# A change to a kernel

A Trainium2 kernel in Tile for eight cores. Each change is traced through the code before it is run; then its result is given, and at the end why.

## The inputs

From the reference program:

~~~python
D_MODEL = 1024
BATCH = 1
SEQ = 512
DEPTH = 1
CHUNK = 64
MIX_WIDTH = D_MODEL
HEAD_DIM = 64
ATTN_WIDTH = MIX_WIDTH // 2
RWKV_WIDTH = MIX_WIDTH - ATTN_WIDTH
ATTN_Q_HEADS = ATTN_WIDTH // HEAD_DIM
ATTN_KV_HEADS = 2
ATTN_GROUP = ATTN_Q_HEADS // ATTN_KV_HEADS
WINDOW = 128
WINDOW_CHUNKS = WINDOW // CHUNK
ROPE_THETA = 10000.0
RWKV_HEADS = RWKV_WIDTH // HEAD_DIM
RWKV_N = HEAD_DIM
D_DECAY_LORA = 32
D_AAA_LORA = 32
D_GATE_LORA = 96
D_FF = 2816
NORM_EPS = 1e-5
RWKV_GN_EPS = 64e-5
MASK_VALUE = -1e30
Q_COLS = ATTN_Q_HEADS * HEAD_DIM
KV_COLS = ATTN_KV_HEADS * HEAD_DIM
ATTN_COLS = Q_COLS + 2 * KV_COLS
RWKV_R_END = RWKV_WIDTH
RWKV_K_END = 2 * RWKV_WIDTH
RWKV_V_END = 3 * RWKV_WIDTH
RWKV_W_END = RWKV_V_END + D_DECAY_LORA
RWKV_A_END = RWKV_W_END + D_AAA_LORA
RWKV_COLS = RWKV_A_END + D_GATE_LORA
IN_COLS = ATTN_COLS + RWKV_COLS
kernel_name = "hymba_swa_sink_rwkv7_macaron"
~~~

The reference program's inputs, by name, type and shape, before any split over the cores:

~~~text
x: bfloat16 [1, 512, 1024]
ffn1_norm: bfloat16 [1024]
ffn1_w_gate: bfloat16 [1024, 2816]
ffn1_w_up: bfloat16 [1024, 2816]
ffn1_w_down: bfloat16 [2816, 1024]
mix_norm: bfloat16 [1024]
w_in: bfloat16 [1024, 2464]
attn_sinks: bfloat16 [8]
rwkv_shift_mu: bfloat16 [1696]
rwkv_w0: bfloat16 [512]
rwkv_w2: bfloat16 [32, 512]
rwkv_a0: bfloat16 [512]
rwkv_a2: bfloat16 [32, 512]
rwkv_g2: bfloat16 [96, 512]
rwkv_k_k: bfloat16 [512]
rwkv_k_a: bfloat16 [512]
rwkv_r_k: bfloat16 [8, 64]
rwkv_ln_w: bfloat16 [512]
rwkv_ln_b: bfloat16 [512]
w_out: bfloat16 [1024, 1024]
ffn2_norm: bfloat16 [1024]
ffn2_w_gate: bfloat16 [1024, 2816]
ffn2_w_up: bfloat16 [1024, 2816]
ffn2_w_down: bfloat16 [2816, 1024]
final_norm: bfloat16 [1024]
~~~

## The kernel

This version passes the check below. Parts that the changes do not touch are left out, as marked.

~~~python
import math
from contextlib import ExitStack
import ml_dtypes
import numpy as np
import concourse.bass as bass
from concourse import mybir
BF = mybir.dt.bfloat16
F32 = mybir.dt.float32
I32 = mybir.dt.int32
ALU = mybir.AluOpType
ACTF = mybir.ActivationFunctionType
AX = ("core_a", "core_b", "hbm")
GROUPS = [list(range(8))]
D = 1024
FF = 352
MT = ((0, 128), (128, 128), (256, 96))
CDEC = 0.5 * math.exp(-0.5)
MAGIC = 1597463007.0
ORDER = (
    "f10*18 f11*2 f10*3 f11*4 f10*3 f11 f10*9 f11 f10*4 f11 f10*3 f11*3 f10*3 f11*4 f10*3 f11*2 n0 f11*3 "
    "n0 setup n0 setup*4 m0 f11*6 n0*3 f11 n0 f11 n0 f11*6 n0*3 f11*3 n0*4 f11*7 m0*2 f11*3 m0*5 n1 m0*2 "
    "g0 m0 n1 m0*2 n1 m0*6 g0*2 n1*3 m0 t0*2 g0 m0 g0 m0*2 t0*2 m0 n1*3 m0*2 n1 g0 n1 m0 n1 g0*3 m0*2 "
    "v0*2 m0*2 n1*3 m0*2 v0 m0 t0*2 v0*3 m0 v0*2 m0*5 t0 m0 w0*2 m0 load2*2 m1*2 t0*2 m0*3 m1*2 m0 m1*4 "
    "m0 m1 u0 m1 t0 m0*3 m1*3 g1 u0 m1*2 m0 m1*5 m0*2 w0 t0 m0 m1 t0*4 m0 w0 m1 w0 g1 t1*2 g1 m0 m1 m0 m1 "
    "w0 m1 g1 m0*3 t0 t1*2 w0 m0 w0*2 m0 m1*2 t0 t1*2 u0 m0 m1 m0 m1*2 t0 u0 m0*3 m1 m0*2 g1 m0 m1*2 m0 "
    "m1 m0*5 t0 m1 u0 m0 g1 m1 t0 m0 m1*3 u0 g1 m0*3 w1*2 u1 m1 g1*2 u0 t1 m0 u0 m0 m1 u1 t1*2 t0 w1 u0*2 "
    "m1 w1 m0*2 w1 m0*3 w1 t1 w1 t1 m0 t1*2 w1*2 m1 m0*4 u0 m1 u1 t1*2 t0*2 m1 m0*3 u0 m1 m0 u1 m1*2 m0 "
    "m1*6 m0 u1 u0*2 m1 m0 m1 u0 u1 m0*2 u0 m0 m1 t1 m1 u0*2 u1 m0*3 t1 m1 u1 q0 m0*2 m1*2 t1 q0*2 u1*3 "
    "m0 t1 m1 u1 m1 t1 m0*5 u1*2 m1 t1 u1 m1 t1*2 m0*4 m1*3 u1 m0*2 t1 m1 u1*2 m1 m0 t1*2 m0*3 m1*5 t0 "
    "m1*2 t0*2 m0 m1*2 m0*3 m1*3 t0 m1*4 t0*2 m1*3 o0*2 m1 v1*2 o0*3 m1*4 v1 o0*3 m1*3 v1 o0 m1 q1 m1 v1 "
    "o0*3 m1 q1*2 o0 m1 v1*3 o0*2 m1*3 o0*3 m1*3 o0 t1 m1*6 o0*2 m1*3 t1*2 m1 b0 m1*5 b0 m1*4 b0*4 o1*2 "
    "b0*2 o1*3 b0*2 o1 b0 o1*2 b0*4 o1*11 f20*2 o1*2 b1 f20*2 b1*5 f20 b1*6 f20 b1*3 f20*15 f21*2 f20*4 "
    "f21*2 f20*2 f21*6 f20 f21*2 f20*2 f21*6 f20*4 f21*2 f20*3 f21*7 f20 f21*3 f20*2 y0 f21*4 y0*5 f21*3 "
    "y0*3 f21 y0 f21*2 y1 y0*4 y1 y0 y1*4 y0*2 y1 y0 y1*11 y0*2 y1*2 "
)
def input_shard_spec():
    return {
        "ffn1_w_gate": (None, AX),
        "ffn1_w_up": (None, AX),
        "ffn1_w_down": (AX, None),
        "ffn2_w_gate": (None, AX),
        "ffn2_w_up": (None, AX),
        "ffn2_w_down": (AX, None),
        "attn_sinks": (AX,),
        "rwkv_w0": (AX,),
        "rwkv_w2": (None, AX),
        "rwkv_a0": (AX,),
        "rwkv_a2": (None, AX),
        "rwkv_g2": (None, AX),
        "rwkv_k_k": (AX,),
        "rwkv_k_a": (AX,),
        "rwkv_r_k": (AX, None),
        "rwkv_ln_w": (AX,),
        "rwkv_ln_b": (AX,),
    }
def _consts():
    p = np.arange(128)
    ident = np.eye(128, dtype=np.float32)
    sel = (p[:, None] % 16 == np.arange(16)[None, :]).astype(np.float32)
    same = (p[:, None] // 64) == (p[None, :] // 64)
    strict = ((p[:, None] < p[None, :]) & same).astype(np.float32)
    incl = ((p[:, None] <= p[None, :]) & same).astype(np.float32)
# ... lines 63 to 75 left out
    cf = cs.astype(np.float32)
    return ident.astype(ml_dtypes.bfloat16), cb.astype(ml_dtypes.bfloat16), cf
def kernel(tc, ins, outs):
    nc = tc.nc
    V, S, T, P, SY = nc.vector, nc.scalar, nc.tensor, nc.gpsimd, nc.sync
# ... lines 81 to 89 left out
    ) as pp:
        def wt(shape, dt, name, tag=None):
            return wp.tile(shape, dt, name=name, tag=tag or name)
        def st(shape, dt, name, bufs=2):
            return ap.tile(shape, dt, name=name, tag=name, bufs=bufs)
        def pmm(shape=(128, 512), dt=F32):
            return pp.tile(list(shape), dt, name="pmm", tag="mm", bufs=2)
        def ptt(shape, dt=F32):
            return pp.tile(list(shape), dt, name="ptt", tag="t", bufs=1)
        def pss_(h, shape, dt=F32):
            return pp.tile(list(shape), dt, name="ps%d" % h, tag="s%d" % h, bufs=2)
        def pz(shape, dt=F32):
            return pp.tile(list(shape), dt, name="pz", tag="z", bufs=1)
        cb = wt([128, cb_np.shape[1]], BF, "cb")
        cf = wt([128, cf_np.shape[1]], F32, "cf")
        xt = wt([128, 4, D], BF, "xt")
        wg1, wu1 = wt([128, 8, FF], BF, "wg1"), wt([128, 8, FF], BF, "wu1")
        wd1 = wt([128, 3, D], BF, "wd1")
        xo = wt([64, D], BF, "xo")
        prm = wt([48, 128], BF, "prm")
# ... lines 110 to 122 left out
        S.dma_start(out=ident[:], in_=id_d[:])
        SY.dma_start(out=xt[:, 0], in_=x3[0:128])
        SY.dma_start(out=xt[:, 1], in_=x3[128:256])
        S.dma_start(out=pr1[:], in_=ins["ffn1_norm"].rearrange("(a b) -> a b", b=128))
        wg_s = ins["ffn1_w_gate"].rearrange("(o p) f -> p o f", p=128)
        wu_s = ins["ffn1_w_up"].rearrange("(o p) f -> p o f", p=128)
        for k in (0, 4):
            SY.dma_start(out=wg1[:, k : k + 4], in_=wg_s[:, k : k + 4])
            SY.dma_start(out=wu1[:, k : k + 4], in_=wu_s[:, k : k + 4])
        def load_down(dst, src):
            SY.dma_start(out=dst[:, 0:2], in_=src[0:256].rearrange("(o p) f -> p o f", p=128))
            SY.dma_start(out=dst[0:96, 2], in_=src[256:352])
        SY.dma_start(out=xt[:, 2], in_=x3[256:384])
        SY.dma_start(out=xt[:, 3], in_=x3[384:512])
        load_down(wd1, ins["ffn1_w_down"])
        SY.dma_start(out=cb[:], in_=cb_d[:])
        V.memset(prm[:], 0.0)
# ... lines 140 to 162 left out
        for n, nm in enumerate(("mix_norm", "ffn2_norm", "final_norm")):
            SY.dma_start(out=prm[8 * n : 8 * n + 8], in_=ins[nm].rearrange("(a b) -> a b", b=128))
        SY.dma_start(out=prm[35:36, 0:64], in_=mu[1536:1600].unsqueeze(0))
        for n, nm in enumerate(("rwkv_w0", "rwkv_a0", "rwkv_k_k", "rwkv_k_a")):
            SY.dma_start(out=prm[36 + n : 37 + n, 0:64], in_=ins[nm][:].unsqueeze(0))
        SY.dma_start(out=prm[40:41, 0:64], in_=ins["rwkv_r_k"][:])
        SY.dma_start(out=prm[41:42, 0:96], in_=mu[1600:1696].unsqueeze(0))
        sel1, sel4 = cb[:, 0:16], cb[:, 16:32]
        mask2 = cb[:, 32:288]
# ... lines 172 to 181 left out
        P.dma_start(out=epsd[:], in_=ep_d[:])
        onesf = wt([128, 128], F32, "onesf")
        P.memset(onesf[:], 1.0)
        rc1 = wt([128, 4, D], BF, "rc1")
        rco = wt([128, 4, D], BF, "rco")
        rc2 = wt([128, 4, D], BF, "rc2")
# ... lines 188 to 190 left out
        with tc.collective(
            replica_groups=GROUPS,
            shared_outs=[rc1[:], rco[:], rc2[:], ha[0][:], ha[1][:], hb[0][:], hb[1][:], yo[0][:], yo[1][:]],
            sems=18,
        ) as cc:
            sems = list(cc.sems)
            def exchange(out, src, **kw):
                s = sems.pop(0)
                inc = cc.remote_dma_broadcast_einops(out, src, remote_sem=s, **kw)
                cc.wait_inc(s, inc, acquire=[out])
# ... lines 201 to 204 left out
            T.transpose(pp1[:], pr1[:], ident[0:8, 0:8])
            g1 = wt([128, 8], F32, "g1")
            V.tensor_copy(g1[:], pp1[:])
            h0 = wt([128, 8, 512], BF, "h0")
            ssx = wt([128, 4], F32, "ssx")
            rx = [None, None]
            rb = [None, None]
            dgs = [None, None]
            def x_load(i):
                pt, pb = pss_(0, [128, 5, 128], BF), pss_(1, [128, 3, 128], BF)
                for k in range(8):
                    T.transpose(pt[:, k] if k < 5 else pb[:, k - 5], xt[:, i, 128 * k : 128 * k + 128], ident[:])
                tk = slice(128 * i, 128 * i + 128)
                V.tensor_tensor(
                    out=h0[:, 0:5, tk],
                    in0=pt[:, 0:5],
                    in1=g1[:, 0:5].unsqueeze(2).broadcast_to([128, 5, 128]),
                    op=ALU.mult,
                )
                for k in range(5, 8):
                    S.activation(out=h0[:, k, tk], in_=pb[:, k - 5], func=ACTF.Copy, scale=g1[:, k : k + 1])
            def x_sq(i):
                junk = st([128, D], BF, "junk", bufs=1)
                S.activation(out=junk[:], in_=xt[:, i], func=ACTF.Square, accum_out=ssx[:, i : i + 1])
            def x_norm(h):
                ms = st([128, 2], F32, "ms")
                rx[h] = st([128, 2], F32, "rx")
                V.tensor_scalar(
                    out=ms[:],
                    in0=ssx[:, 2 * h : 2 * h + 2],
                    scalar1=1.0 / D,
                    scalar2=1e-5,
                    op0=ALU.mult,
                    op1=ALU.add,
                )
                P.tensor_tensor(out=rx[h][:], in0=ms[:], in1=mhalf[:, 0:2], op=ALU.pow)
                dg = st([128, 2, 128], F32, "dg")
                for i in range(2):
                    V.tensor_scalar(
                        out=dg[:, i], in0=ident[:], scalar1=rx[h][:, i : i + 1], scalar2=None, op0=ALU.mult
                    )
                dgs[h] = dg
            def x_rb(h):
                dg = dgs[h]
                prb = pss_(0, [128, 256])
                T.matmul(prb[:], lhsT=onesf[:], rhs=dg[:].rearrange("p i t -> p (i t)"), start=True, stop=True)
                rb[h] = st([128, 256], F32, "rb")
                S.copy(rb[h][:], prb[:])
            def params():
                V.tensor_copy(prm[32:41, 64:128], prm[32:41, 0:64])
                pps = ptt([128, 48], BF)
                T.transpose(pps[:], prm[:], ident[0:48, 0:48])
                V.tensor_copy(par[:], pps[:])
                V.tensor_scalar(out=par[:, 0:24], in0=pps[:, 0:24], scalar1=12.0, scalar2=None, op0=ALU.mult)
                V.tensor_scalar(out=par2[:, 0:2], in0=par[:, 36:38], scalar1=0.5, scalar2=None, op0=ALU.mult)
                V.tensor_scalar(out=par2[:, 2:3], in0=par[:, 39:40], scalar1=0.5, scalar2=None, op0=ALU.mult)
                V.tensor_scalar(
                    out=par2[:, 3:4], in0=par[:, 39:40], scalar1=-1.0, scalar2=1.0, op0=ALU.mult, op1=ALU.add
                )
                V.tensor_scalar(out=par2[:, 4:5], in0=par[:, 38:39], scalar1=-0.5, scalar2=None, op0=ALU.mult)
                V.tensor_scalar(
                    out=par2[:, 5:10], in0=par[:, 32:37], scalar1=-1.0, scalar2=1.0, op0=ALU.mult, op1=ALU.add
                )
                V.tensor_scalar(
                    out=par2[:, 10:11], in0=par[:, 41:42], scalar1=-1.0, scalar2=1.0, op0=ALU.mult, op1=ALU.add
                )
            def params2():
                V.tensor_copy(lor[64:96, 0, 64:128], lor[0:32, 0, 0:64])
                V.tensor_copy(lor[96:128, 1, 64:128], lor[32:64, 1, 0:64])
                V.tensor_scalar(out=nsn[:], in0=snk[:], scalar1=-1.0, scalar2=None, op0=ALU.mult)
                V.tensor_copy(snf[:], snk[:])
                V.tensor_scalar(out=g2h[:], in0=g2[:], scalar1=0.5, scalar2=None, op0=ALU.mult)
            par, par2 = wt([128, 48], F32, "par"), wt([128, 11], F32, "par2")
            snf, nsn = wt([128, 1], F32, "snf"), wt([128, 1], F32, "nsn")
            g2h = wt([96, 64], BF, "g2h")
            gm, gf, gl = (par[:, 8 * n : 8 * n + 8] for n in range(3))
            mus = [par[:, 32 + n : 33 + n] for n in range(4)]
            mugd = par[0:96, 41:42]
            kk_p, rk_p = par[:, 38:39], par[:, 40:41]
            w0h, a0h, kah, kac, kkn = (par2[:, n : n + 1] for n in range(5))
            nus = [par2[:, 5 + n : 6 + n] for n in range(4)]
            nugd = par2[0:96, 10:11]
            xT = [wt([128, 2, 8, 32], F32, "xT%d" % n) for n in range(4)]
            def x_own():
                pxo = ptt([128, 8, 64], BF)
                for k in range(8):
                    T.transpose(pxo[:, k], xo[:, 128 * k : 128 * k + 128], ident[0:64, 0:64])
                S.copy(
                    xT[0][:].rearrange("p h k c -> p k h c"),
                    pxo[:].rearrange("p k (h c) -> p k h c", h=2),
                )
            def partial(i, lhs, rhs, rc, scale=None, ph=1):
                part = st([128, D], BF, "part", bufs=3)
                for n in range(2):
                    ps = pss_(ph, [128, 512])
                    for j, (l, r) in enumerate(zip(lhs, rhs)):
                        T.matmul(ps[:], lhsT=l, rhs=r[:, 512 * n : 512 * n + 512], start=j == 0, stop=j == len(lhs) - 1)
                    yield
                    yield 0.65
                    dst = part[:, 512 * n : 512 * n + 512]
                    if n == 0 or (i % 2 == 0 and scale is None):
                        S.activation(out=dst, in_=ps[:], func=ACTF.Copy, scale=1.0 if scale is None else scale)
                        yield
                    elif scale is None:
                        V.tensor_copy(dst, ps[:])
                        yield
                    else:
                        V.tensor_scalar(out=dst, in0=ps[:], scalar1=scale, scalar2=None, op0=ALU.mult)
                        yield
                exchange(rc[:, i], part[:], rearrange="R (S q) f -> S (R q) f")
                yield
            def ffn(h, rhs, wg, wu, wd, rc, norm=None, wait=None):
                H = st([128, 3, 256], BF, "H")
                pss, heads = [], {}
                split = (0, 4, 8) if norm is not None and h == 0 else (0, 8)
                def gate_up(m, k0, k1):
                    o, n = MT[m]
                    for gu, w in enumerate((wg, wu)):
                        for k in range(k0, k1):
                            first = k == 0 and gu == 0
                            with ExitStack() as es:
                                if not first:
                                    es.enter_context(tc.issue_after(heads[m].ins))
                                mm = T.matmul(
                                    pss[m][:n, gu],
                                    lhsT=w[:, k, o : o + n],
                                    rhs=rhs(k),
                                    start=first,
                                    stop=k == 7,
                                    skip_group_check=True,
                                )
                            if first:
                                heads[m] = mm
                def glu(m):
                    o, n = MT[m]
                    ps = pss[m]
                    th, t = st([128, 256], F32, "th"), st([128, 256], F32, "tg")
                    gt = ps[:n, 0]
                    if norm is not None:
                        gn = st([128, 256], F32, "gn")
                        V.tensor_tensor(out=gn[:n], in0=ps[:n, 0], in1=norm[0][h][:n], op=ALU.mult)
                        yield
                        gt = gn[:n]
                    S.activation(out=th[:n], in_=gt, func=ACTF.Tanh, scale=0.5)
                    yield
                    if norm is not None:
                        V.tensor_tensor(out=t[:n], in0=gt, in1=ps[:n, 1], op=ALU.mult)
                        yield
                        V.scalar_tensor_tensor(
                            out=H[:n, m], in0=th[:n], scalar=1.0, in1=t[:n], op0=ALU.add, op1=ALU.mult
                        )
                        yield
                    else:
                        V.scalar_tensor_tensor(out=t[:n], in0=th[:n], scalar=1.0, in1=gt, op0=ALU.add, op1=ALU.mult)
                        yield
                        V.tensor_tensor(out=H[:n, m], in0=t[:n], in1=ps[:n, 1], op=ALU.mult)
                        yield
                if len(split) == 3:
                    pss.extend((pmm([128, 2, 256]), pmm([128, 2, 256]), pz([128, 2, 256])))
                    for a, b in zip(split[:-1], split[1:]):
                        for m in range(3):
                            gate_up(m, a, b)
                            yield
                            yield 0.86
                            if b == 4:
                                if m == 2:
                                    x_norm(0)
                                    yield
                                    x_load(2)
                                    yield
                                    x_load(3)
                                    yield
                                continue
                            if m == 0:
                                x_rb(0)
                                yield
                            yield from glu(m)
                    x_own()
                    yield
                    yield "gu"
                    yield 1.7
                else:
                    for m in range(3):
                        pss.append(pmm([128, 2, 256]) if m < 2 else pz([128, 2, 256]))
                        gate_up(m, 0, 4)
                        yield
                        yield 0.86
                        gate_up(m, 4, 8)
                        yield
                        yield 0.86
                        if m == 0 and wait is not None:
                            yield (wait,)
                            x_sq(2)
                            yield
                            x_sq(3)
                            yield
                            x_norm(1)
                            yield
                            x_rb(1)
                            yield
                        yield from glu(m)
                        yield "m%d" % m
                    yield 0.9
                for i in range(2):
                    yield from partial(
                        2 * h + i,
                        [H[:n, m, 128 * i : 128 * i + 128] for m, (o, n) in enumerate(MT)],
                        [wd[:n, m] for m, (o, n) in enumerate(MT)],
                        rc,
                        None if norm is None else norm[1][h][:, i : i + 1],
                        1 if norm is not None else h,
                    )
            def reduce_norm(h, rc, sel, n, gain, hdst, out_dt_name):
                ps = ptt([128, 8, 2, 16])
                for i in range(2):
                    for k in range(8):
                        T.matmul(
                            ps[:, k, i], lhsT=rc[:, 2 * h + i, 128 * k : 128 * k + 128], rhs=sel, start=True, stop=True
                        )
                yield
                xn = xT[n + 1][:, h]
                V.tensor_tensor(out=xn, in0=ps[:].rearrange("p k i q -> p k (i q)"), in1=xT[n][:, h], op=ALU.add)
                yield
                sq = st([128, 8, 32], BF, "sq")
                S.activation(out=sq[:], in_=xn, func=ACTF.Square)
                yield
                xg = st([128, 8, 32], F32, "xg")
                V.tensor_tensor(out=xg[:], in0=xn, in1=gain.unsqueeze(2).broadcast_to([128, 8, 32]), op=ALU.mult)
                yield
                yield 1.2
                p2 = ptt([128, 32])
                T.matmul(p2[:], lhsT=ones[0:2], rhs=epsd[:], start=True, stop=False)
                for k in range(8):
                    T.matmul(p2[:], lhsT=ones, rhs=sq[:, k], start=False, stop=k == 7)
                yield
                r, a = st([128, 32], F32, "nr"), st([128, 32], F32, "nra")
                V.tensor_scalar(
                    out=r[:].bitcast(I32), in0=p2[:].bitcast(I32), scalar1=-0.5, scalar2=MAGIC, op0=ALU.mult, op1=ALU.add
                )
                yield
                V.tensor_tensor(out=a[:], in0=r[:], in1=r[:], op=ALU.mult)
                yield
                V.tensor_tensor(out=a[:], in0=a[:], in1=p2[:], op=ALU.mult)
                yield
                V.scalar_tensor_tensor(out=a[:], in0=a[:], scalar=-10.0 / 3.0, in1=a[:], op0=ALU.add, op1=ALU.mult)
                yield
                V.scalar_tensor_tensor(out=r[:], in0=a[:], scalar=5.0, in1=r[:], op0=ALU.add, op1=ALU.mult)
                yield
                hs = st([128, 8, 2, 16], BF, "hs")
                V.tensor_tensor(
                    out=hs[:].rearrange("p k i q -> p k (i q)"),
                    in0=xg[:],
                    in1=r[:].unsqueeze(1).broadcast_to([128, 8, 32]),
                    op=ALU.mult,
                )
                yield
                if hdst is not None:
                    exchange(hdst[:], hs[:], repeat="R p k i q -> S p R k i q")
                    yield
                yield 1.6
                return hs
            St = [None]
            gates = [None, None]
# ... lines 468 to 478 left out
            def mix_init():
                for h in range(2):
                    P.memset(zin[h][:], 0.0)
                    P.memset(bt[h][:], 0.0)
                    P.memset(kt[h][:], 0.0)
                    P.memset(cus[h][:], 0.0)
                P.memset(vm[64:128, 0], 0.0)
            def proj(h, dst, w):
                for k in range(8):
                    for i in range(2):
                        T.matmul(dst[64 * i : 64 * i + 64], lhsT=w[:, k], rhs=ha[h][:, :, k, i, :], start=k == 0, stop=k == 7)
            def mix(h):
# ... lines 491 to 498 left out
                def pj(j):
                    proj(h, prs[j], wrkv[:, :, j] if j < 3 else wlo[:, :, 0:64])
# ... lines 501 to 528 left out
                yield
                yield from shift(2, (0, 2), (("r_", F32), ("v_", BF)))
                r_, v_ = xsh[0], xsh[2]
                yield 1.4
                z = pss_(h, [128, 2, 128])
# ... lines 534 to 563 left out
                def ch(t):
                    return t.rearrange("p (c t) -> p c t", c=2)
                X = ctx[h]
                X.update(r_=r_, v_=v_, pc=pc)
                ar = X["ar"] = st([128, 2, 128], BF, "ar")
                bk = X["bk"] = st([128, 2, 128], BF, "bk")
# ... lines 570 to 574 left out
                yield
                q1, k2 = st([128, 128], F32, "q1"), st([128, 128], F32, "k2")
                X["k2"] = k2
                V.scalar_tensor_tensor(out=q1[:], in0=tha[:], scalar=1.0, in1=k_[:], op0=ALU.add, op1=ALU.mult)
                yield
                pss = pss_(h, [128, 2])
# ... lines 581 to 590 left out
                yield
                V.scalar_tensor_tensor(out=bk[:, 0], in0=q1[:], scalar=kkn, in1=ei[:], op0=ALU.mult, op1=ALU.mult)
                yield
                V.scalar_tensor_tensor(out=k2[:], in0=q1[:], scalar=kah, in1=kc[:], op0=ALU.mult, op1=ALU.add)
                yield
                V.tensor_tensor(out=bk[:, 1], in0=k2[:], in1=ei[:], op=ALU.mult)
                yield
                V.tensor_tensor(out=ch(ar[:, 1]), in0=ch(r_[:]), in1=e_[:, :, 1:65], op=ALU.mult)
                yield
                yield 3.5
# ... lines 601 to 688 left out
                yield
                m1 = st([128, 2, 64], BF, "m1")
                for c in range(2):
                    V.scalar_tensor_tensor(
                        out=m1[:, c], in0=id64, scalar=pc[:, c], in1=pm1[:, c], op0=ALU.mult, op1=ALU.add
                    )
                    yield
                states = []
                s_in = St[0]
                for n in range(4):
# ... lines 699 to 701 left out
                    states.append(s_in)
                    if h == 1 and n == 3:
                        break
                    pst = pss_(h, [128, 64])
                    T.matmul(pst[ob], lhsT=bt[h][:, i, c], rhs=zf[:, i, 1], start=True, stop=False)
                    T.matmul(pst[ob], lhsT=kt[h][:, i, c], rhs=vt[:, i], start=False, stop=s_in is None)
                    if s_in is not None:
                        T.matmul(pst[ob], lhsT=m1[ib, c], rhs=s_in[ib], start=False, stop=True)
                    yield
                    s_out = st([128, 64], BF, "St", bufs=6)
# ... lines 712 to 719 left out
                for i in range(2):
# ... lines 721 to 725 left out
                    for c in range(2):
                        s_c = states[2 * i + c]
                        if s_c is not None:
                            T.matmul(
                                py[64 * c : 64 * c + 64],
# ... lines 731 to 764 left out
            def gk_part(h, a, gk):
                X = ctx[h]
                if a == 0:
                    for i in range(2):
                        pgk = pss_(h, [128, 128])
                        b = slice(64 * i, 64 * i + 64)
                        T.matmul(pgk[:], lhsT=X["bk"][b, 1], rhs=X["ar"][b, a], start=True, stop=True)
                        yield
                        V.tensor_tensor(out=gk[:, i], in0=pgk[:], in1=mask2[:, 0:128], op=ALU.mult)
                        yield
                    return
                gkr = st([128, 2, 128], BF, "gkr")
                for i in range(2):
                    pgk = pss_(h, [128, 128])
                    b = slice(64 * i, 64 * i + 64)
                    T.matmul(pgk[:], lhsT=X["bk"][b, 1], rhs=X["ar"][b, a], start=True, stop=True)
                    yield
                    S.copy(gkr[:, i], pgk[:])
                    yield
                V.tensor_tensor(
                    out=gk[:],
                    in0=gkr[:],
                    in1=mask2[:, 128 * a : 128 * a + 128].unsqueeze(1).broadcast_to([128, 2, 128]),
                    op=ALU.mult,
                )
                yield
            def mix_w(h):
                X = ctx[h]
                bkd = st([128, 2, 128], BF, "bkd")
                V.tensor_tensor(
                    out=bkd[:].rearrange("p j (c t) -> p j c t", c=2),
                    in0=X["bk"][:].rearrange("p j (c t) -> p j c t", c=2),
                    in1=X["pc"].unsqueeze(1).broadcast_to([128, 2, 2, 64]),
                    op=ALU.mult,
                )
                yield
                yield 0.5
                ptb = pss_(h, [128, 128], BF)
                T.transpose(ptb[:], bkd[:, 0], ident[:])
                yield
                for c in range(2):
                    cs_ = slice(64 * c, 64 * c + 64)
                    V.tensor_tensor(
                        out=bt[h][cs_, :, c],
                        in0=ptb[cs_].rearrange("p (i c) -> p i c", i=2),
                        in1=X["inv"][cs_].unsqueeze(2).broadcast_to([64, 2, 64]),
                        op=ALU.mult,
                    )
                    yield
                ptc = pss_(h, [128, 128], BF)
                T.transpose(ptc[:], bkd[:, 1], ident[:])
                yield
                for c in range(2):
                    cs_ = slice(64 * c, 64 * c + 64)
                    S.copy(kt[h][cs_, :, c], ptc[cs_].rearrange("p (i c) -> p i c", i=2))
                    yield
            def mix_u(h):
                X = ctx[h]
                gbq = X["gbq"] = st([128, 2, 128], BF, "gbq")
                for i in range(2):
                    pgm = pss_(h, [128, 128])
                    b = slice(64 * i, 64 * i + 64)
                    T.matmul(pgm[:], lhsT=X["bk"][b, 0], rhs=X["ar"][b, 1], start=True, stop=True)
                    yield
                    V.scalar_tensor_tensor(
                        out=gbq[:, i],
                        in0=pgm[:],
                        scalar=X["inv"][:, i : i + 1],
                        in1=mask2[:, 128:256],
                        op0=ALU.mult,
                        op1=ALU.mult,
                    )
                    yield
                gkq = X["gkq"] = st([128, 2, 128], BF, "gkq")
                yield from gk_part(h, 1, gkq)
                yield 0.5
                rk = st([128, 128], BF, "rk")
                V.scalar_tensor_tensor(out=rk[:], in0=X["r_"][:], scalar=rk_p, in1=X["k2"][:], op0=ALU.mult, op1=ALU.mult)
                yield
                psb = pss_(h, [128, 2])
                T.matmul(psb[:], lhsT=rk[:], rhs=blk2, start=True, stop=True)
                yield
                bon = st([128, 2], F32, "bon")
                V.tensor_copy(bon[:], psb[:])
                yield
                yield ("g%d" % h,)
                t2 = X["t2"] = st([128, 2, 64], F32, "t2")
                P.tensor_tensor(
                    out=t2[:], in0=X["vt"][:], in1=bon[:].unsqueeze(2).broadcast_to([128, 2, 64]), op=ALU.mult
                )
                yield
                P.tensor_tensor(out=t2[:], in0=t2[:], in1=lnb[:].unsqueeze(1).broadcast_to([128, 2, 64]), op=ALU.add)
                yield
                P.tensor_tensor(out=t2[:], in0=t2[:], in1=gates[h][0][:], op=ALU.mult)
                yield
            def mix_q(h):
                X = ctx[h]
                qt = X["qt"] = st([128, 128], BF, "qt")
                pq = pss_(h, [128, 128])
                for i in range(2):
                    ib = slice(64 * i, 64 * i + 64)
                    T.matmul(pq[ib], lhsT=X["zf"][:, i, 0], rhs=X["gbq"][:, i], start=True, stop=False)
                    T.matmul(pq[ib], lhsT=ident[:, ib], rhs=X["ar"][:, 1], start=False, stop=True)
                yield
                S.copy(qt[:], pq[:])
                yield
# ... lines 871 to 887 left out
            def gate(h):
# ... lines 889 to 926 left out
                gates[h][1] = lg
                P.tensor_tensor(out=lg[:], in0=gg[:], in1=lnw[:].unsqueeze(1).broadcast_to([128, 2, 64]), op=ALU.mult)
                yield
            def attn(h):
# ... lines 931 to 936 left out
                V.tensor_tensor(
                    out=ro[:],
                    in0=pq[:].unsqueeze(2).broadcast_to([128, 2, 2, 128]),
                    in1=cs[:, h].unsqueeze(1).broadcast_to([128, 2, 2, 128]),
                    op=ALU.mult,
                )
# ... lines 943 to 1025 left out
                V.tensor_tensor(
                    out=mixed[h][:, :, 0:64], in0=po[:], in1=den[:].unsqueeze(2).broadcast_to([128, 2, 64]), op=ALU.mult
                )
                yield
            def w_out(h):
                for i in range(2):
                    pm = pss_(h, [128, 128], BF)
                    T.transpose(pm[:], mixed[h][:, i], ident[:])
                    yield
                    yield 0.3
                    mt = st([128, 128], BF, "mt")
                    S.copy(mt[:], pm[:])
                    yield
                    yield from partial(2 * h + i, [mt[:]], [wout[:]], rco, None, h)
            def final(h):
# ... lines 1041 to 1060 left out
                yield
            def r0(h):
                return lambda k: h0[:, k, 256 * h : 256 * h + 256]
            def r2(h):
                return lambda k: hb[h][:, :, k].rearrange("p R i q -> p i R q")
            def setup():
                params()
                yield
                params2()
                yield
                mix_init()
                yield
                yield 0.1
            def load2():
                V.tensor_copy(wg2[:, 0, 0:1], ha[1][:, 0, 0, 0, 0:1])
                V.tensor_copy(wu2[:, 0, 0:1], ha[1][:, 0, 0, 0, 0:1])
                V.tensor_copy(wd2[:, 0, 0:1], ha[1][:, 0, 0, 0, 0:1])
                SY.dma_start(out=wg2[:], in_=ins["ffn2_w_gate"].rearrange("(o p) f -> p o f", p=128))
                load_down(wd2, ins["ffn2_w_down"])
                SY.dma_start(out=wu2[:], in_=ins["ffn2_w_up"].rearrange("(o p) f -> p o f", p=128))
                yield 0.1
            def run(jobs):
                live = {}
                for tok in ORDER.split():
                    name, _, n = tok.partition("*")
                    if name not in live:
                        live[name] = jobs[name][1]()
                    for _ in range(int(n or 1)):
                        id0 = nc.get_next_instruction_name()
                        dt = next(live[name], "END")
                        LOG.append("ATOM %s %s %s %r" % (name, id0, nc.get_next_instruction_name(), dt))
            x_load(0)
            x_load(1)
            x_sq(0)
            x_sq(1)
            jobs = {
                "f10": ((), lambda: ffn(0, r0(0), wg1, wu1, wd1, rc1, (rb, rx))),
                "setup": ((("f10", 0.0),), setup),
                "f11": ((("f10gu", 0.0),), lambda: ffn(1, r0(1), wg1, wu1, wd1, rc1, (rb, rx), "f10")),
                "n0": ((("f10", 1.2), ("setup", 0.0)), lambda: reduce_norm(0, rc1, sel4, 0, gm, ha[0], "a")),
                "load2": ((("n1", 2.0),), load2),
                "m0": ((("n0", 0.8), ("f11", 0.0)), lambda: mix(0)),
                "g0": ((("m0z", 0.0),), lambda: gate(0)),
                "g1": ((("m1z", 0.0), ("g0", 0.0)), lambda: gate(1)),
                "t0": ((("v0", 0.0),), lambda: attn(0)),
                "v0": ((("m0n", 0.5),), lambda: attn_v(0)),
                "v1": ((("m1n", 0.5), ("t0", 0.0)), lambda: attn_v(1)),
                "w0": ((("m0n", 0.5),), lambda: mix_w(0)),
                "w1": ((("m1n", 0.5),), lambda: mix_w(1)),
                "u0": ((("m0n", 0.5),), lambda: mix_u(0)),
                "u1": ((("m1n", 0.5),), lambda: mix_u(1)),
                "q0": ((("m0zf", 0.5),), lambda: mix_q(0)),
                "q1": ((("m1zf", 0.5),), lambda: mix_q(1)),
                "n1": ((("f11", 1.0), ("m0z", 0.0)), lambda: reduce_norm(1, rc1, sel4, 0, gm, ha[1], "a")),
                "m1": ((("n1", 2.5), ("m0n", 0.5)), lambda: mix(1)),
                "t1": ((("v1", 0.0), ("t0", 0.0)), lambda: attn(1)),
                "o0": ((("m0", 0.0), ("t0", 0.0)), lambda: w_out(0)),
                "b0": ((("o0", 2.0),), lambda: reduce_norm(0, rco, sel1, 1, gf, hb[0], "b")),
                "o1": ((("m1", 0.0), ("t1", 0.0)), lambda: w_out(1)),
                "b1": ((("o1", 2.0),), lambda: reduce_norm(1, rco, sel1, 1, gf, hb[1], "b")),
                "f20": ((("b0", 1.0),), lambda: ffn(0, r2(0), wg2, wu2, wd2, rc2)),
                "f21": ((("b1", 1.0), ("f20", 0.0)), lambda: ffn(1, r2(1), wg2, wu2, wd2, rc2)),
                "y0": ((("f20", 2.0),), lambda: final(0)),
                "y1": ((("f21", 2.0),), lambda: final(1)),
            }
            wd2 = wt([128, 3, D], BF, "wd2", "xt")
            wg2 = wt([128, 8, FF], BF, "wg2")
            wu2 = wt([128, 8, FF], BF, "wu2")
            with tc.manual_schedule(engines={mybir.EngineType.PE, mybir.EngineType.DVE, mybir.EngineType.Activation}):
                LOG = []
# ... lines 1131 to 1134 left out
~~~

## The check

Each version is built for the chip and then run in the instruction-level simulator with its race detector on. The run must end, and the outputs must be finite and agree with the reference within bounds. A version can fail by a data race, a semaphore race, a deadlock, NaN or inf, wrong values, a read of memory that it has not written, or a refusal by the build. The simulator fills memory that was never written with NaN and refuses most reads of bytes that still belong to an earlier tile. Tile gives a tile its slot at its first write; tiles of one tag take their slots in the order in which the code first writes them, while other ready work may be reordered; a deadlock over slots is found when the kernel is built.

## Change 1, to the kernel above

~~~diff
--- before.py
+++ after.py
@@ -18,20 +18,20 @@
 MAGIC = 1597463007.0
 ORDER = (
     "f10*18 f11*2 f10*3 f11*4 f10*3 f11 f10*9 f11 f10*4 f11 f10*3 f11*3 f10*3 f11*4 f10*3 f11*2 n0 f11*3 "
-    "n0 setup n0 setup*4 m0 f11*6 n0*3 f11 n0 f11 n0 f11*6 n0*3 f11*3 n0*4 f11*7 m0*2 f11*3 m0*5 n1 m0*2 "
-    "g0 m0 n1 m0*2 n1 m0*6 g0*2 n1*3 m0 t0*2 g0 m0 g0 m0*2 t0*2 m0 n1*3 m0*2 n1 g0 n1 m0 n1 g0*3 m0*2 "
-    "v0*2 m0*2 n1*3 m0*2 v0 m0 t0*2 v0*3 m0 v0*2 m0*5 t0 m0 w0*2 m0 load2*2 m1*2 t0*2 m0*3 m1*2 m0 m1*4 "
-    "m0 m1 u0 m1 t0 m0*3 m1*3 g1 u0 m1*2 m0 m1*5 m0*2 w0 t0 m0 m1 t0*4 m0 w0 m1 w0 g1 t1*2 g1 m0 m1 m0 m1 "
-    "w0 m1 g1 m0*3 t0 t1*2 w0 m0 w0*2 m0 m1*2 t0 t1*2 u0 m0 m1 m0 m1*2 t0 u0 m0*3 m1 m0*2 g1 m0 m1*2 m0 "
-    "m1 m0*5 t0 m1 u0 m0 g1 m1 t0 m0 m1*3 u0 g1 m0*3 w1*2 u1 m1 g1*2 u0 t1 m0 u0 m0 m1 u1 t1*2 t0 w1 u0*2 "
-    "m1 w1 m0*2 w1 m0*3 w1 t1 w1 t1 m0 t1*2 w1*2 m1 m0*4 u0 m1 u1 t1*2 t0*2 m1 m0*3 u0 m1 m0 u1 m1*2 m0 "
-    "m1*6 m0 u1 u0*2 m1 m0 m1 u0 u1 m0*2 u0 m0 m1 t1 m1 u0*2 u1 m0*3 t1 m1 u1 q0 m0*2 m1*2 t1 q0*2 u1*3 "
-    "m0 t1 m1 u1 m1 t1 m0*5 u1*2 m1 t1 u1 m1 t1*2 m0*4 m1*3 u1 m0*2 t1 m1 u1*2 m1 m0 t1*2 m0*3 m1*5 t0 "
-    "m1*2 t0*2 m0 m1*2 m0*3 m1*3 t0 m1*4 t0*2 m1*3 o0*2 m1 v1*2 o0*3 m1*4 v1 o0*3 m1*3 v1 o0 m1 q1 m1 v1 "
-    "o0*3 m1 q1*2 o0 m1 v1*3 o0*2 m1*3 o0*3 m1*3 o0 t1 m1*6 o0*2 m1*3 t1*2 m1 b0 m1*5 b0 m1*4 b0*4 o1*2 "
-    "b0*2 o1*3 b0*2 o1 b0 o1*2 b0*4 o1*11 f20*2 o1*2 b1 f20*2 b1*5 f20 b1*6 f20 b1*3 f20*15 f21*2 f20*4 "
-    "f21*2 f20*2 f21*6 f20 f21*2 f20*2 f21*6 f20*4 f21*2 f20*3 f21*7 f20 f21*3 f20*2 y0 f21*4 y0*5 f21*3 "
-    "y0*3 f21 y0 f21*2 y1 y0*4 y1 y0 y1*4 y0*2 y1 y0 y1*11 y0*2 y1*2 "
+    "m0 f11*4 n0 setup n0 f11*2 setup*4 f11*2 n0*3 f11*6 n0*3 f11*3 n0*3 f11 n0*3 f11*7 m0*2 f11*2 n1 "
+    "m0*3 n1*4 m0 n1 m0*3 n1 m0 n1 m0 g0 n1*4 v0*2 m0 g0 n1*3 m0 v0 m0*5 v0 m0 g0 m0 g0 t0*2 v0*2 m0*2 "
+    "v0*2 t0*2 m0*2 v1*2 load2*2 m0*4 g0 t0*2 v1 m1*2 m0*4 v1 m0 m1*2 v1 m0 v1 m0*2 m1*2 v1*2 w0*2 m0 m1 "
+    "w0 m1 m0 t0 w0*3 m1*5 m0 t0*2 m1*2 t1*2 w0*3 m0*2 m1*5 m0 u0 m0 g0 m1 t1*2 u0 m1*3 g0 m0 u0 m1 u0 "
+    "g0*2 g1 m1*2 m0 t1*2 m1*3 m0 u0 m1 t1 u0 m0*3 m1 g1 m0 m1*2 t1*2 u0 m1*2 m0*3 t1*6 u0 m0 w1*2 m1*3 "
+    "m0*2 w1 m1 m0*5 m1 m0*2 m1 m0*7 w1*2 m0*5 w1 m1 m0 w1 m0 t1 w1*2 m1 t1 m0*5 u1 m0*2 m1 u1 u0*2 t1 u1 "
+    "m1 m0*3 u0 m1 t1 m0 u0 t1 u1 t0 m0*4 t0 m1 u1 u0*2 t1 m0*3 u1 t0 u0 t0*2 m1*3 t0 m0 t0 u0 m1 m0 u0*2 "
+    "q0 m0 m1 t0 m0 m1 g1 t0 t1*2 m0*2 t0 u1 g1 m1*2 q0*2 t1 u1 m0 m1 u1*2 m1 t1*2 u1 m0*3 t0 m1 t1 t0 "
+    "m0*2 m1*2 g1 m0 t0*2 t1*2 m1*2 m0*5 m1*2 m0*4 m1*3 m0*2 t0 m1*2 m0 t0*2 u1 m1 u1*2 m0*3 t0 m1 t0*2 "
+    "m0 u1 m1*3 m0*3 g1 m1*2 o0*2 u1 g1 m1*2 o0 u1*2 m1*5 o0*2 g1*2 m1*6 o0*3 m1*4 o0 m1*3 o0*4 q1 m1 "
+    "q1*2 o0*2 m1*3 o0*3 m1*3 o0 m1*3 o0*2 b0 m1*5 b0*2 m1*7 b0*3 m1*3 b0 m1 o1*2 m1*3 b0 o1 b0 o1*2 b0*3 "
+    "o1*3 b0*3 o1*11 f20*2 o1*2 b1 f20*2 b1*5 f20 b1*6 f20 b1*3 f20*15 f21*2 f20*6 f21*2 f20*3 f21*2 f20 "
+    "f21*4 f20*3 f21*2 f20*3 f21*2 f20 f21*4 f20*2 f21*2 y0 f21*7 y0 f21*3 y0*4 f21 y0 f21*3 y0*2 f21*3 "
+    "y0*4 f21 y0*3 f21*2 y1 y0*2 y1*12 y0*2 y1*7 "
 )
 def input_shard_spec():
     return {
@@ -238,6 +238,8 @@
                     op1=ALU.add,
                 )
                 P.tensor_tensor(out=rx[h][:], in0=ms[:], in1=mhalf[:, 0:2], op=ALU.pow)
+                if h == 1:
+                    return
                 dg = st([128, 2, 128], F32, "dg")
                 for i in range(2):
                     V.tensor_scalar(
@@ -250,6 +252,18 @@
                 T.matmul(prb[:], lhsT=onesf[:], rhs=dg[:].rearrange("p i t -> p (i t)"), start=True, stop=True)
                 rb[h] = st([128, 256], F32, "rb")
                 S.copy(rb[h][:], prb[:])
+            def x_second():
+                yield 6.0
+                for i in (2, 3):
+                    x_sq(i)
+                    yield
+                x_norm(1)
+                yield
+                for i in (2, 3):
+                    V.tensor_scalar(out=xt[:, i], in0=xt[:, i], scalar1=rx[1][:, i - 2 : i - 1], scalar2=None, op0=ALU.mult)
+                    yield
+                    x_load(i)
+                    yield
             def params():
                 V.tensor_copy(prm[32:41, 64:128], prm[32:41, 0:64])
                 pps = ptt([128, 48], BF)
@@ -313,7 +327,7 @@
                         yield
                 exchange(rc[:, i], part[:], rearrange="R (S q) f -> S (R q) f")
                 yield
-            def ffn(h, rhs, wg, wu, wd, rc, norm=None, wait=None):
+            def ffn(h, rhs, wg, wu, wd, rc, norm=None):
                 H = st([128, 3, 256], BF, "H")
                 pss, heads = [], {}
                 split = (0, 4, 8) if norm is not None and h == 0 else (0, 8)
@@ -370,10 +384,6 @@
                                 if m == 2:
                                     x_norm(0)
                                     yield
-                                    x_load(2)
-                                    yield
-                                    x_load(3)
-                                    yield
                                 continue
                             if m == 0:
                                 x_rb(0)
@@ -392,16 +402,6 @@
                         gate_up(m, 4, 8)
                         yield
                         yield 0.86
-                        if m == 0 and wait is not None:
-                            yield (wait,)
-                            x_sq(2)
-                            yield
-                            x_sq(3)
-                            yield
-                            x_norm(1)
-                            yield
-                            x_rb(1)
-                            yield
                         yield from glu(m)
                         yield "m%d" % m
                     yield 0.9
@@ -429,7 +429,7 @@
                 S.activation(out=sq[:], in_=xn, func=ACTF.Square)
                 yield
                 xg = st([128, 8, 32], F32, "xg")
-                V.tensor_tensor(out=xg[:], in0=xn, in1=gain.unsqueeze(2).broadcast_to([128, 8, 32]), op=ALU.mult)
+                P.tensor_tensor(out=xg[:], in0=xn, in1=gain.unsqueeze(2).broadcast_to([128, 8, 32]), op=ALU.mult)
                 yield
                 yield 1.2
                 p2 = ptt([128, 32])
@@ -791,7 +791,7 @@
             def mix_w(h):
                 X = ctx[h]
                 bkd = st([128, 2, 128], BF, "bkd")
-                V.tensor_tensor(
+                P.tensor_tensor(
                     out=bkd[:].rearrange("p j (c t) -> p j c t", c=2),
                     in0=X["bk"][:].rearrange("p j (c t) -> p j c t", c=2),
                     in1=X["pc"].unsqueeze(1).broadcast_to([128, 2, 2, 64]),
@@ -839,7 +839,7 @@
                 yield from gk_part(h, 1, gkq)
                 yield 0.5
                 rk = st([128, 128], BF, "rk")
-                V.scalar_tensor_tensor(out=rk[:], in0=X["r_"][:], scalar=rk_p, in1=X["k2"][:], op0=ALU.mult, op1=ALU.mult)
+                P.scalar_tensor_tensor(out=rk[:], in0=X["r_"][:], scalar=rk_p, in1=X["k2"][:], op0=ALU.mult, op1=ALU.mult)
                 yield
                 psb = pss_(h, [128, 2])
                 T.matmul(psb[:], lhsT=rk[:], rhs=blk2, start=True, stop=True)
@@ -1096,7 +1096,8 @@
             jobs = {
                 "f10": ((), lambda: ffn(0, r0(0), wg1, wu1, wd1, rc1, (rb, rx))),
                 "setup": ((("f10", 0.0),), setup),
-                "f11": ((("f10gu", 0.0),), lambda: ffn(1, r0(1), wg1, wu1, wd1, rc1, (rb, rx), "f10")),
+                "x1": ((), x_second),
+                "f11": ((("f10gu", 0.0), ("x1", 0.0)), lambda: ffn(1, r0(1), wg1, wu1, wd1, rc1)),
                 "n0": ((("f10", 1.2), ("setup", 0.0)), lambda: reduce_norm(0, rc1, sel4, 0, gm, ha[0], "a")),
                 "load2": ((("n1", 2.0),), load2),
                 "m0": ((("n0", 0.8), ("f11", 0.0)), lambda: mix(0)),
~~~

### Trace

1. The diff in its own order.
 - `ORDER`: every line after the first is replaced; the first, `"f10*18 f11*2 ... n0 f11*3 "`, stays.
 - `x_norm`: returns early for `h == 1`, before `dg`.
 - `x_second`: a new generator. It does `x_sq(2)`, `x_sq(3)`, `x_norm(1)`, an in-place scaling of `xt[:, 2]` and `xt[:, 3]`, and `x_load(2)`, `x_load(3)` into `h0[:, :, 256:512]` through tags `s0` and `s1`.
 - `ffn`: loses `wait`, loses `x_load(2)` and `x_load(3)` in half 0, and loses the wait block with `x_sq`, `x_norm(1)` and `x_rb(1)` in half 1.
 - `reduce_norm`: `xg` goes from V to P.
 - `mix_w`: `bkd` goes from V to P.
 - `mix_u`: `rk` goes from V to P.
 - `jobs`: gains `"x1"`; `f11` depends on it and loses `norm`.

2. `ORDER` and atom counts. `run` does `for tok in ORDER.split()` and `next(live[name], "END")`, so a job advances only by its tokens and a surplus token is harmless.
 - The new f10: the first split gives 2+2+2 yields plus one for `x_norm(0)`, 7. The second gives 2+1+4, 2+4 and 2+4, 19. `x_own`, `"gu"` and 1.7 give 3. Two `partial` calls of 7 give 14. The sum is 43.
 - `ORDER` holds 18+3+3+9+4+3+3+3 = 46 tokens for f10. The older generator had 45 yields, so 46 was its count with END. Three tokens are now surplus.
 - The new f11: three tiles of 4+3+1 give 24, then 1, then 14, which is 39. `ORDER` holds 21 in the first line and 27 after it, 48, the older count of 47 plus END. The table therefore still describes the older generators, but it runs both to their end.

3. Are the moved producers of n0 and n1 still ahead of their readers? `reduce_norm` has 14 yields, 15 with END. In n0, atom 4 reads `gain`, which is `par[:, 0:8]`. The table gives n0, n0, setup (runs `params`), n0, then `setup*4`, then `n0*3`, so `par` is written before atom 4. The n1 tokens are 1+4+1+1+1+4+3 = 15, all ahead of the first `m1`, and f11 is exhausted before the first `n1`. No fault here.

4. Does the first `m0`, now ahead of `setup`, read something unwritten? In the older table that atom already came before the exchange of n0, so it cannot have needed `ha[0]`. Whether it touches `par` is in the left-out head of `mix`; this stays open and carries no verdict.

5. `x_norm` with `h == 1`. It would write `ms` and `rx[1]` and skip `dg`. `x_rb(1)` no longer has a caller, so `dgs[1]` staying `None` is never dereferenced. The early return is consistent with its callers.

6. `x_second` read alone. `x_sq(i)` reads `xt[:, i]` before the scaling. `rx[1]` is [128, 2] and is indexed with `i - 2`, so columns 0 and 1. The scaling reads and writes the same bytes elementwise with an identical pattern, and `x_load(i)` reads `xt` afterwards, a dependency Tile tracks. With the rows normalized beforehand, calling `ffn` without `norm` is coherent: the plain branch of `glu` forms (tanh+1)·gate·up. As a design the generator holds.

7. Is `x_second` ever executed? Its only reference is `"x1": ((), x_second)`. `run` makes `live[name] = jobs[name][1]()` only for a name in `ORDER`. The names in the table are f10, f11, n0, n1, setup, load2, m0, m1, g0, g1, t0, t1, v0, v1, w0, w1, u0, u1, q0, q1, o0, o1, b0, b1, f20, f21, y0 and y1. The token `x1` does not occur. The dependency `("x1", 0.0)` in element 0 of the tuple has no effect, since `run` uses element `[1]` only. Four lines after `LOG = []` are left out, but the diff does not alter them.

8. Does anything else write the second half of `h0`? Before `jobs`, the code calls `x_load(0)` and `x_load(1)`, which write `h0[:, k, 0:128]` and `h0[:, k, 128:256]` for k = 0..7. The calls for 2 and 3 that stood in f10 are removed by this diff. Their only remaining home is `x_second`. Columns 256..511 of all eight k therefore have no writer in the printed code.

9. Who reads them first? `f11` uses `r0(1)`, which is `h0[:, k, 256:512]`. After `f10*18` comes `f11*2`. Its first atom runs `gate_up(0, 0, 4)`: `T.matmul(pss[0][:128, 0], lhsT=wg1[:, 0, 0:128], rhs=h0[:, 0, 256:512], start=True...)`. The moving operand is 256 columns that nothing wrote. Trips k = 1..3, a middle trip such as m = 1, k = 4, and the last at m = 2, k = 7 for `wu1` read such columns too. The tile as a whole has been written in its first half, so its slot exists and the build has an address. The check fills these bytes with NaN, so any value carried on would reach `rc1` and the outputs as NaN.

10. The moves to P. `xg` takes `xT`, written by V into SBUF, and `par`; both are SBUF tiles. The output is an `st` tile in SBUF. The Trainium skill's PSUM page says GpSimd cannot access PSUM, and no PSUM operand appears there. `rk` takes `X["k2"]` and `rk_p` from SBUF; `r_` comes from the left-out `shift`. `bkd` takes `X["bk"]` from SBUF; where `pc` is formed is left out. Whether P's `scalar_tensor_tensor` form is accepted is not something the Trainium skill says. These could fail at the build, but nothing printed shows it.

11. Slot deadlock. The reordering of jobs over `s0`, `s1`, `mm` and `t` could in principle close a cycle at build, but `attn`, `attn_v`, `gate`, `shift` and `final` are partly left out, so no cycle can be formed from the lines shown.

12. Weighing. The missing `x1` token is certain on every schedule: the matmuls of f11 read 256 columns of `h0` per k that no instruction writes. NaN in the outputs would be the consequence of the same read, so it ranks second. A build refusal over the P operands or a slot cycle is only possible. The forecast is a failure at the read of never-written memory.

Verdict before the run: it reads memory that it has not written, or goes out of bounds (chance of passing: 3 in 100).

### Result

The version was refused by the build.

~~~text
ValueError: I-1878: Engine Pool is invalid for TensorScalarPtr instruction. Must be DVE. A scalar_tensor_tensor runs only on the Vector engine (DVE), and the compiler refuses the program. Use nc.vector.scalar_tensor_tensor
~~~

## Trying a fix

The message says that a `scalar_tensor_tensor` becomes a TensorScalarPtr instruction, that engine Pool is invalid for it, and that it must be DVE. The change moved one such call, `P.scalar_tensor_tensor(out=rk[:], ...)` in `mix_u`, from V to P. Step 10 left that form open. Every other printed `scalar_tensor_tensor` is on V, and `xg` and `bkd` are plain `P.tensor_tensor`, so those two moves stay. The repair returns only `rk` to V. The refusal also hides the fault of steps 7 to 9: `ORDER` never names `x1`, so `h0[:, :, 256:512]` has no writer. `x_second` does its work in eight atoms: one delay, two squares, one norm, two scalings and two loads. `x1*8` must stand before the first `f11`; after `f10*18` no tile of tags `s0` or `s1` is in use.

~~~diff
--- before.py
+++ after.py
@@ -18,5 +18,5 @@
 MAGIC = 1597463007.0
 ORDER = (
-    "f10*18 f11*2 f10*3 f11*4 f10*3 f11 f10*9 f11 f10*4 f11 f10*3 f11*3 f10*3 f11*4 f10*3 f11*2 n0 f11*3 "
+    "f10*18 x1*8 f11*2 f10*3 f11*4 f10*3 f11 f10*9 f11 f10*4 f11 f10*3 f11*3 f10*3 f11*4 f10*3 f11*2 n0 f11*3 "
     "m0 f11*4 n0 setup n0 f11*2 setup*4 f11*2 n0*3 f11*6 n0*3 f11*3 n0*3 f11 n0*3 f11*7 m0*2 f11*2 n1 "
     "m0*3 n1*4 m0 n1 m0*3 n1 m0 n1 m0 g0 n1*4 v0*2 m0 g0 n1*3 m0 v0 m0*5 v0 m0 g0 m0 g0 t0*2 v0*2 m0*2 "
@@ -840,5 +840,5 @@
                 yield 0.5
                 rk = st([128, 128], BF, "rk")
-                P.scalar_tensor_tensor(out=rk[:], in0=X["r_"][:], scalar=rk_p, in1=X["k2"][:], op0=ALU.mult, op1=ALU.mult)
+                V.scalar_tensor_tensor(out=rk[:], in0=X["r_"][:], scalar=rk_p, in1=X["k2"][:], op0=ALU.mult, op1=ALU.mult)
                 yield
                 psb = pss_(h, [128, 2])
~~~

With `rk` on V the refused form is gone, and `x1*8` writes columns 256 to 511 of `h0` before `f11` reads them. `rx` has two buffers, so `rx[0]` stays live beside `rx[1]`, and no new SBUF tile is added. The remaining risk is a slot cycle in the left-out parts of `mix`, `gate` and `attn`, since the first line of the table gives `f11` eight more atoms than its new count needs. A pass is likely. Chance of passing: 83 in 100.

The patched version passed the check.

The run confirms that the patched version passes; it was not run on a chip. The patch cures the refusal and gives up only the move of `rk` to Pool. No run returned `rk` to V without adding `x1*8`, so the need for `x1*8` rests on steps 7 to 9. The forecast blames the first line for "eight more atoms"; that line gives `f11` 21, and the surplus is the whole table's 48 against 40.

## Why change 1 failed

The rule that decides comes from the message: this opcode runs only on the Vector engine. Opcode and engine suffice for the refusal; operand memories, shapes and run order play no part. Before the change the line stood on `V`, which met the rule. The moves of `xg` and `bkd` use `tensor_tensor`, an opcode that the first kernel already ran on `P`.

The missing token is a separate fault with its own rule: a job in `jobs` runs only through its tokens in `ORDER`. What the omission alone would have given was not run.

On a chip. The build refuses this version, so no program exists and nothing reaches a chip.

The trace in hindsight. Step 10 stood at the right line and left open whether P accepts `scalar_tensor_tensor`. It tested the operands for PSUM and did not settle the opcode. The printed code gave a warning: every `scalar_tensor_tensor` before the change was on `V`, while printed Pool compute was only `memset` and `tensor_tensor`. That is a sign, not the rule; the message supplies the rule.

Step 12 then ranked the refusal below the unwritten half of `h0`, treating an unsettled legality as merely possible. A refused build comes before any simulated read, so an open legality question should have weighed more.

Steps 7 to 9 hold as a reading of the table, and the patched version adds the tokens. Step 2 miscounts the surplus: f10 has 43 yields and needs 44 tokens with END, so 46 leaves two, not three.

To carry over. When an instruction is moved from the Vector engine to Pool, check the opcode on that engine as well as its operands' memories: `tensor_tensor` was accepted here, `scalar_tensor_tensor` was not, and a build refusal precedes any fault at run time.
